# A change to a kernel

A Trainium2 kernel in raw Bass. Each change is traced through the code before it is run; then its result is given, and at the end why.

## The inputs

From the reference program:

~~~python
D_MODEL = 1024
BATCH = 1
SEQ = 512
DEPTH = 2
DEC_BATCH = 1
DEC_SEQ = 32
PAST_LEN = 1024
CHUNK = 64
N_EVEN = (DEPTH + 1) // 2
N_ODD = DEPTH // 2
D_A = D_MODEL // 2
D_B = D_MODEL // 2
CONV_A_WIDTH = 31
POOL_WINDOWS = (2, 4, 8, 16)
N_POOL_GROUPS = len(POOL_WINDOWS)
D_POOL_GROUP = D_B // N_POOL_GROUPS
POOL_BUF = max(POOL_WINDOWS) - 1
D_IN_EVEN = 2 * D_A + D_B
D_C = D_MODEL
CONV_C_WIDTH = 3
PEER_HEADS = 8
PEER_NKEYS = 128
PEER_EXPERTS = PEER_NKEYS * PEER_NKEYS
PEER_TOPK = 16
PEER_DQ = 256
PEER_DHALF = PEER_DQ // 2
PEER_BLOCK = 128
N_MOD = 6
EPS = 1e-6
kernel_name = 'hybrid_conv_pool_peer_stream_step'
~~~

The reference program's inputs, by name, type and shape:

~~~text
x_prompt: float32 [1, 512, 1024]
x_sample: float32 [1, 32, 1024]
state_conv_a: float32 [1, 1, 30, 512]
state_pool_b: float32 [1, 1, 15, 512]
state_conv_c: float32 [1, 1, 2, 1024]
c_prompt: float32 [1, 1024]
c_sample: float32 [1, 1024]
norm_mix_g: float32 [2, 1024]
norm_ffn_g: float32 [2, 1024]
w_ada: float32 [2, 1024, 6144]
b_ada: float32 [2, 6144]
w_in_even: float32 [1, 1024, 1536]
dw_a: float32 [1, 31, 512]
db_a: float32 [1, 512]
ln_a_g: float32 [1, 512]
ln_a_b: float32 [1, 512]
w_pool: float32 [1, 4, 128, 128]
pool_scale: float32 [1, 512]
w_out_even: float32 [1, 1024, 1024]
w_in_odd: float32 [1, 1024, 3072]
dw_c: float32 [1, 3, 1024]
w_out_odd: float32 [1, 1024, 1024]
peer_wq: float32 [2, 1024, 2048]
peer_k1: float32 [2, 8, 128, 128]
peer_k2: float32 [2, 8, 128, 128]
peer_u: float32 [2, 16384, 1024]
peer_v: float32 [2, 16384, 1024]
final_g: float32 [1024]
~~~

## The kernel

This version passes the check below. Parts that the changes do not touch are left out, as marked.

~~~python
from contextlib import ExitStack, contextmanager
import numpy as np
import concourse.bass as bass
from concourse import mybir
ALU = mybir.AluOpType
ACT = mybir.ActivationFunctionType
AX = mybir.AxisListType
F32 = mybir.dt.float32
F16 = mybir.dt.float16
U32 = mybir.dt.uint32
P = 128
D = 1024
KD = D // P
LAYERS = 2
NP_, NS_ = 512, 32
T = NP_ + NS_
HALF = T // 2
# ... lines 18 to 22 left out
HEADS, NKEYS, TOPK = 8, 128, 16
# ... lines 24 to 26 left out
SLOT = 4096
RING = 4
PAIRS = 4
# ... lines 30 to 35 stand in the diff
FRONT = tuple(ADA_SLOTS + IN_SLOTS[l] + OUT_SLOTS + Q_SLOTS for l in range(LAYERS))
EA_PAD, EB_PAD, EC_PAD = WA - 1, PB, WC - 1
EA_W, EB_W, EC_W = T + 2 * EA_PAD, T + 2 * EB_PAD, T + 2 * EC_PAD
# ... lines 39 to 46 left out
class Count:
    def __init__(self, n=0):
        self.n, self.turns = n, []
    def at(self, ahead=0):
        value = self.n + ahead
        for turn, per in self.turns:
            value = turn * per + value
        return value
    def over(self, by):
        value = self.n // by
        for turn, per in self.turns:
            value = turn * (per // by) + value
        return value
@contextmanager
def loop(eng, times, *steps):
    with eng.Fori(0, times) as turn:
        starts = [c.n for c, _ in steps]
        for c, per in steps:
            c.turns.append((turn, per))
        yield turn
        for (c, per), start in zip(steps, starts):
            c.turns.pop()
            assert c.n - start == per, (c.n - start, per)
            c.n = start + per * times
class Walk:
    def __init__(self):
        self.use, self.act, self.dve = Count(), Count(), Count()
    def take(self, reader, n=1):
        self.use.n += n
        (self.act if reader == "act" else self.dve).n += n
        return self.use.n - 1
    def steps(self, act=0, dve=0):
# ... lines 79 to 85 stand in the diff
        last += [use + 4 * (s + 1) for s in range(IN_SLOTS[l])]
        use += 4 * IN_SLOTS[l]
        act += (12, 16)[l]
        if l == 0:
# ... lines 90 to 111 stand in the diff
        def sem(name):
            return ctx.enter_context(nc.semaphore(name))
        X = sb("X", [P, KD, T])
        H = sb("H", [P, KD, T])
        ACCF = sb("ACC", [P, KD * T])
        ACC = ACCF[:, :].rearrange("p (k t) -> p k t", k=KD)
        Z = ACC
        ring = sb("ring", [P, RING, SLOT])
# ... lines 120 to 128 left out
        scale = sb("scale", [P, LAYERS, 2, KD, 2])
# ... lines 130 to 133 left out
        def part(at, *shape, dt=F32):
            n = int(np.prod(shape))
            assert at + n <= 18176, at + n
            v = arena[:, at:at + n]
            if dt is not F32:
                v = v.bitcast(dt)
            names = "abcd"[:len(shape)]
            if len(shape) > 1:
                sizes = {k: s for k, s in zip(names, shape)}
                v = v.rearrange(f"p ({' '.join(names)}) -> p {' '.join(names)}", **sizes)
            return v
# ... lines 145 to 148 left out
        EB = part(2416, KA, EB_W)
# ... lines 150 to 152 left out
        PL = part(11360, KA, T)
        SG = part(13536, 2, T)
        PT = part(14624, 2, EB_W)
# ... lines 156 to 159 left out
        CAND = part(8704, HEADS, TOPK * TOPK)
        GG = part(8704, TOPK, P)
# ... lines 162 to 168 left out
        ROWS = part(17152, SUB, P)
# ... lines 170 to 172 left out
        IF = small[:, 512:768].rearrange("p (j h k) -> p j h k", j=2, h=HEADS)
        C8 = small[:, 768:896].rearrange("p (h k) -> p h k", h=HEADS)
# ... lines 175 to 186 stand in the diff
        mm_done = sem("mm_done")
        act_read = sem("act_read")
        dve_read = sem("dve_read")
        consts_made, pads_made, c_in = sem("consts_made"), sem("pads_made"), sem("c_in")
        c_sigmoid, cact_ready, mod_ready = sem("c_sigmoid"), sem("cact_ready"), sem("mod_ready")
        x_ready, sq_ready, std_ready, xn_ready, h_ready = (sem(x) for x in "x_ready sq_ready std_ready xn_ready h_ready".split())
        glu_ready, pooled, conv_ready, centered, ln_sig, z_ready = (
            sem(x) for x in "glu_ready pooled conv_ready centered ln_sig z_ready".split())
# ... lines 195 to 203 stand in the diff
        SEG = ((0, NP_, 0), (NP_, T, 1))
        mod_at = {"sh1": 0, "sc1": 1, "g1": 2, "sh2": 3, "sc2": 4, "g2": 5}
# ... lines 206 to 208 left out
        M1, M2 = (0, 1, 3, 5), (2, 4, 6, 7)
        STEPS = T // STEP
        PASSES = ((0, 0), (0, 1), (1, 0))
        def ps(u, n=T):
            return PS[:, u % PAIRS, 0:n]
        def ps_halves(u):
            return PS[:, u % PAIRS, :].rearrange("p (b c) -> p b c", b=2)[:, :, 0:HALF]
        block = ctx.enter_context(nc.Block())
        @block.sync
# ... lines 218 to 279 stand in the diff
            sp.wait_ge(y_out, 16 * KD)
# ... lines 281 to 287 stand in the diff
                if last[pair] is not None:
                    who, value = last[pair]
                    pe.wait_ge(act_read if who == "act" else dve_read, value)
                u = w.take(reader)
                last[pair] = (reader, (w.act if reader == "act" else w.dve).at())
                return u
            def drained():
                for who, count in ((act_read, w.act), (dve_read, w.dve)):
                    if count.n:
                        pe.wait_ge(who, count.at())
            def from_turn_before(reader):
                count = w.act if reader == "act" else w.dve
                for i in range(PAIRS):
                    last[(w.use.n + i) % PAIRS] = (reader, count.at(i - PAIRS + 1))
# ... lines 302 to 317 left out
            def column_sums(src, chunks, semaphore, value, gap=0):
                u = begin("dve")
                for k in range(chunks):
                    pe.wait_ge(semaphore, value + k)
                    for a, b, s in SEG:
                        mm = pe.matmul(ps(u)[:, a:b], ones[:, :], src[:, k, a + s * gap:b + s * gap],
                                       start=(k == 0), stop=(k == chunks - 1))
                mm.then_inc(mm_done, 1)
            def ada_slots():
                for _ in range(4):
                    wt = slot_ready()
                    u = begin("dve")
                    for m in range(4):
                        for k in range(KD):
# ... lines 332 to 337 stand in the diff
                ada_slots()
                drained()
                with loop(pe, ADA_SLOTS // 4 - 1, *w.steps(dve=4), (slot, 4)):
# ... lines 341 to 344 left out
                project(IN_SLOTS[l], H, ["act"] * 12 if l == 0 else ["act"] * 16 + ["dve"] * 8,
                        lambda k: pe.wait_ge(h_ready, 2 * KD * l + k + 1))
                if l == 0:
                    pe.wait_ge(pool_in, 16)
                    for g in range(KA):
                        pe.wait_ge(pooled, g + 1)
                        u = begin("act")
                        for a, b, _ in SEG:
                            mm = pe.matmul(ps(u)[:, a:b], wpool[:, g, :], PL[:, g, a:b], start=True, stop=True)
# ... lines 354 to 359 left out
                else:
                    project(OUT_SLOTS, Z, ["dve"] * 8, lambda k: pe.wait_ge(z_ready, KA + k + 1))
                column_sums(H, KD, sq_ready, NORM[2 * l + 1] + 1)
                project(Q_SLOTS, H, ["act"] * NQ, lambda k: pe.wait_ge(h_ready, 2 * KD * l + KD + k + 1))
                pe.wait_ge(keys_in, 16 * (l + 1))
                pe.wait_ge(act_read, w.act.at())
                for t in range(5):
                    n = P if t < 4 else NS_
                    for j in range(2):
                        u = begin("dve")
                        for q in range(8):
# ... lines 371 to 376 stand in the diff
                        for a in range(4):
                            mm = pe.transpose(ps(u, 512)[:, a * P:(a + 1) * P], GG[:, 4 * j + a, :], ident[:, :])
                        mm.then_inc(mm_done, 1)
                    for j in range(2):
                        u = begin("act")
                        pe.transpose(ps(u, P), IF[:, j, :, :].rearrange("p h k -> p (h k)"), ident[:, :]).then_inc(mm_done, 1)
                    drained()
                    with loop(pe, 4 if t < 4 else 1, *w.steps(act=8), (sub, 4)):
# ... lines 385 to 387 left out
                        for which, s in ORDER:
                            u = begin("act")
                            if which == 1:
                                pe.wait_ge(bd_ready, sub.at(s + 1))
                                pe.wait_ge(o2_ready, sub.at(s + 1))
                                for i in range(SUB):
                                    mm = pe.matmul(ps(u, 1024)[:, i * P:(i + 1) * P],
                                                   BD[:, i, :, :].rearrange("p h k -> p (h k)"), O2[:, i, :],
                                                   start=True, stop=True)
                            else:
                                pe.wait_ge(o1_ready, sub.at(s + 1))
                                pe.wait_ge(act_read, r_count[s])
                                for i in range(SUB):
                                    mm = pe.matmul(ps(u, 1024)[:, i * P:(i + 1) * P], ROWS[:, i, :], O1[:, s % 2, i, :],
                                                   start=True, stop=True)
                            mm.then_inc(mm_done, 1)
# ... lines 404 to 442 stand in the diff
            def squares(src, dst, chunks, semaphore, value):
                for k in range(chunks):
                    act.wait_ge(semaphore, value + k)
                    act.activation(dst[:, k, :], src[:, k, :], ACT.Square).then_inc(sq_ready, 1)
            def root():
                w.take("dve")
                act.wait_ge(dve_read, w.dve.at())
                act.activation(stat[:, 1, :], stat[:, 0, :], ACT.Sqrt).then_inc(std_ready, 1)
            def modulate(l, which):
                sh = mod_at["sh1" if which == 0 else "sh2"] * KD
                for k in range(KD):
                    act.wait_ge(xn_ready, NORM[2 * l + which] + k + 1)
                    for a, b, s in SEG:
                        ins = act.activation(H[:, k, a:b], H[:, k, a:b], ACT.Identity,
                                             scale=scale[:, l, which, k, s:s + 1], bias=mod[:, l, sh + k, s:s + 1])
# ... lines 458 to 465 left out
            for l in range(LAYERS):
# ... lines 467 to 510 left out
                else:
# ... lines 512 to 514 left out
                    for c in range(2 * KD):
# ... lines 516 to 518 left out
                        else:
                            for a, b, s in SEG:
                                ins = act.copy(EC[:, c - KD, a + EC_PAD * (1 + s):b + EC_PAD * (1 + s)], ps(u)[:, a:b])
                            ins.then_inc(act_read, 1)
                    w.take("dve", KD)
                    act.wait_ge(dve_read, w.dve.at())
                    store_state(out_cp, EC[:, :, NP_:NP_ + EC_PAD])
                    store_state(out_cs, EC[:, :, EC_W - EC_PAD:EC_W])
                w.take("dve", KD)
# ... lines 528 to 543 stand in the diff
                        act.copy(GT[:, 4 * j:4 * j + 4, :].rearrange("p a t -> p (a t)"), ps(u, 512)).then_inc(act_read, 1)
# ... lines 545 to 550 stand in the diff
                            if which == 1:
                                act.wait_ge(mm_done, w.use.at(start - w.use.n + (M2[s - 1] + 1 if s else 0)))
                                u = next_use()
                                act.copy(ROWS.rearrange("p t k -> p (t k)"), ps(u, 1024)).then_inc(act_read, 1)
                            else:
                                if s % 2 == 0:
                                    act.wait_ge(g_written[s // 2], body.at() * 16)
                                u = next_use()
                                dst = stage[:, s // 2, :, SUB * (s % 2):SUB * (s % 2) + SUB, :]
# ... lines 560 to 594 stand in the diff
        def _(pool):
            w, sub = Walk(), Count()
            steps = 0
            def link(ins):
# ... lines 599 to 601 left out
                pool.wait_ge(pool_step, steps)
# ... lines 603 to 618 left out
            for l in range(LAYERS):
# ... lines 620 to 643 left out
                else:
# ... lines 645 to 648 left out
                    w.take("dve", KD)
                w.take("dve", KD + 1)
# ... lines 651 to 657 stand in the diff
                        for s in range(4):
                            tok = bass.ds(turn * STEP + SUB * s, SUB)
                            pool.wait_ge(mm_done, w.use.at(M1[s - 1] + 1 if s else -2))
                            pool.tensor_tensor(BD, GT[:, :, tok].rearrange("p a t -> p t a").unsqueeze(2)
                                               .to_broadcast([P, SUB, HEADS, TOPK]),
                                               head_mask[:, :].unsqueeze(1).unsqueeze(3).to_broadcast([P, SUB, HEADS, TOPK]),
# ... lines 664 to 680 stand in the diff
                return w.take("dve")
# ... lines 682 to 720 left out
            for l in range(LAYERS):
# ... lines 722 to 786 left out
                else:
# ... lines 788 to 791 left out
                    for c in range(KD):
# ... lines 793 to 808 left out
                        for a, b, s in SEG:
                            o = EC_PAD * s
                            ins = dve.tensor_tensor(Z[:, c, a:b], YO[:, c, a + o:b + o], BG[:, c, a:b], ALU.mult)
                        ins.then_inc(z_ready, 1)
# ... lines 813 to 819 stand in the diff
                    def score(q):
# ... lines 821 to 838 left out
                    shape = [P, HEADS, TOPK, TOPK]
# ... lines 840 to 845 left out
                    for h in range(HEADS):
                        ins = dve.match_replace(ZAP[:, h, :], C8[:, h, 0:8], CAND[:, h, :], NEG)
# ... lines 848 to 853 stand in the diff
                    dve.tensor_copy(IF.rearrange("p j h k -> p h j k"), I16)
# ... lines 855 to 857 left out
                    dve.wait_ge(exped, t + 1)
# ... lines 859 to 861 left out
                    for h in range(HEADS):
# ... lines 863 to 869 stand in the diff
                        for s in range(4):
                            tok = bass.ds(turn * STEP + SUB * s, SUB)
                            dve.wait_ge(mm_done, w.use.at(M1[s - 1] + 1 if s else -2))
# ... lines 873 to 875 left out
                            dve.wait_ge(mm_done, w.use.at((-1, 0, 3, 5)[s]))
                            dve.tensor_tensor(O1[:, s % 2, :, :], iota[:, :].unsqueeze(1).to_broadcast([P, SUB, P]),
                                              IT[:, 0, tok].unsqueeze(2).to_broadcast([P, SUB, P]),
# ... lines 879 to 925 stand in the diff
            for k in range(KD):
                dve.scalar_tensor_tensor(out=H[:, k, :], in0=X[:, k, :], scalar=vecs("final_g")[:, k:k + 1],
                                         in1=stat[:, 2, :], op0=ALU.mult, op1=ALU.mult).then_inc(y_ready, 1)
def kernel(**inputs):
# ... lines 930 to 973 left out
    outs = {"y": (P, KD, T), "new_ap": (P, KA, EA_PAD), "new_as": (P, KA, EA_PAD), "new_bp": (P, KA, EB_PAD),
            "new_bs": (P, KA, EB_PAD), "new_cp": (P, KD, EC_PAD), "new_cs": (P, KD, EC_PAD)}
# ... lines 976 to 982 stand in the diff
        a = np.asarray(a)
        return np.ascontiguousarray(a.transpose(2, 1, 0).reshape(a.shape[2], -1))
# ... lines 985 to 987 left out
~~~

## The check

Each version is built for the chip and then run in the instruction-level simulator with its race detector on. The run must end, and the outputs must be finite and agree with the reference within bounds. A version can fail by a data race, a semaphore race, a deadlock, NaN or inf, wrong values, a read of memory that it has not written, or a refusal by the build. The simulator fills memory that was never written with NaN and refuses most reads of bytes that still belong to an earlier tile.

## Change 1, to the kernel above

~~~diff
--- before.py
+++ after.py
@@ -30,6 +30,8 @@
 U_SCALE, W_SCALE = 32.0, 16.0
 GROUPS = NKEYS // 4
 BODIES = GROUPS // 2
+AHEAD = 10
+TILES = 5
 SUB = 8
 STEP = 32
 ADA_SLOTS, IN_SLOTS, OUT_SLOTS, Q_SLOTS = 12, (3, 6), 2, 4
@@ -79,7 +81,7 @@
         return (self.use, act + dve), (self.act, act), (self.dve, dve)
 def _schedule():
     use = act = 0
-    last, gate_act, expert_use, expert_act = [], [], [], []
+    last, residual, gate_act, expert_use, expert_act, expert_end = [], [], [], [], [], []
     for l in range(LAYERS):
         last += [use + s + 1 for s in range(ADA_SLOTS)]
         use += ADA_SLOTS + 1
@@ -90,22 +92,25 @@
             use += KA + 2
             act += KA
         last += [use + 4 * (s + 1) for s in range(OUT_SLOTS)]
-        use += 4 * OUT_SLOTS + 1
+        use += 4 * OUT_SLOTS
+        residual.append(use - act)
+        use += 1
         last += [use + 4 * (s + 1) for s in range(Q_SLOTS)]
         use += NQ
         act += NQ
         gate_act.append(act)
-        use += 5 * 8 + (T // STEP) * 8
-        act += 5 * 6 + (T // STEP) * 8
+        use += TILES * 16 + (T // STEP) * 8
+        act += TILES * 14 + (T // STEP) * 8
         expert_use.append(use)
         expert_act.append(act)
-        use += 12 * GROUPS
-        act += 4 * GROUPS
-    return last, gate_act, expert_use, expert_act
-LAST_USE, GATE_ACT, EXPERT_USE, EXPERT_ACT = _schedule()
+        use += 8 * AHEAD + 12 * (GROUPS - AHEAD)
+        act += 4 * (GROUPS - AHEAD)
+        expert_end.append(use)
+    return last, residual, gate_act, expert_use, expert_act, expert_end
+LAST_USE, RESIDUAL, GATE_ACT, EXPERT_USE, EXPERT_ACT, EXPERT_END = _schedule()
 TILE_LINKS = 11
 def build(nc, xT, vectors, state_a, state_b, state_c, w_pool, keys, front_w, U, V,
-          out_y, out_ap, out_as, out_bp, out_bs, out_cp, out_cs, gates_dram):
+          out_y, out_ap, out_as, out_bp, out_bs, out_cp, out_cs, gates_dram, act_dram, x_dram):
     with ExitStack() as ctx:
         def sb(name, shape, dt=F32):
             return ctx.enter_context(nc.sbuf_tensor(name, shape, dt))
@@ -175,12 +180,14 @@
         ZS = small[:, 896:904]
         RZ = small[:, 904:912]
         stage = ACCF[:, 0:4096].rearrange("p (s g t e) -> p s g t e", s=2, g=BODIES, t=16)
-        H16 = part(0, KD * T).bitcast(F16).rearrange("p (s k t) -> p s k t", s=2, k=KD)
+        H16 = X[:, :, :].rearrange("p k t -> p (k t)").bitcast(F16).rearrange("p (s k t) -> p s k t", s=2, k=KD)
+        ahead = H[:, :, :].rearrange("p (a j) t -> p a j t", a=2)
+        AB = part(0, 2, 4, T)
         GB = arena[:, 4352:4352 + 2 * T * 8]
         WT = part(13056, 2 * 4 * T).bitcast(F16).rearrange("p (g s j t) -> p g s j t", g=2, s=2, j=4)
         AG = stat[:, 0:2, :]
-        raw = {"U": ring[:, 0, :], "V": ring[:, 1, :]}
-        parts = {x: ring[:, 2 + i, :].bitcast(F16).rearrange("p (s n) -> p s n", s=2) for i, x in enumerate("UV")}
+        raw = [ring[:, i, :] for i in range(2)]
+        parts = [ring[:, 2 + i, :].bitcast(F16).rearrange("p (s n) -> p s n", s=2) for i in range(2)]
         PS = ctx.enter_context(nc.psum_tensor("PS", [P, PAIRS, 1024], F32))
         vec_in, x_in, state_in, pool_in, keys_in = (sem(x) for x in "vec_in x_in state_in pool_in keys_in".split())
         slot_in = [sem(f"slot_in{i}") for i in range(RING)]
@@ -195,9 +202,12 @@
         shifted, exped, gates_ready = sem("shifted"), sem("exped"), sem("gates_ready")
         bd_ready, o1_ready, o2_ready = sem("bd_ready"), sem("o1_ready"), sem("o2_ready")
         g_written = [sem(f"g_written{i}") for i in range(2)]
-        raw_in = {x: sem(f"{x}_in") for x in "UV"}
-        high_made = {x: sem(f"{x}_high_made") for x in "UV"}
-        split = {x: sem(f"{x}_split") for x in "UV"}
+        raw_in = [sem(f"raw_in{i}") for i in range(2)]
+        high_made = [sem(f"high_made{i}") for i in range(2)]
+        split = [sem(f"split{i}") for i in range(2)]
+        act_stored = [sem(f"act_stored{i}") for i in range(2)]
+        act_in = [sem(f"act_in{i}") for i in range(2)]
+        x_stored, x_back = sem("x_stored"), sem("x_back")
         h_high, h_split, wf_ready, w_high = sem("h_high"), sem("h_split"), sem("wf_ready"), sem("w_high")
         g_in, w_ready, acc_zero = sem("g_in"), sem("w_ready"), sem("acc_zero")
         dve_step, pool_step, y_ready, y_out, state_out = (sem(x) for x in "dve_step pool_step y_ready y_out state_out".split())
@@ -218,62 +228,100 @@
         def _(sp):
             def load(f):
                 if f == FRONT[0] + (-FRONT[0]) % RING or f == FRONT[0] + (1 - FRONT[0]) % RING:
-                    sp.wait_ge(split["UV"[f % RING]], GROUPS)
+                    sp.wait_ge(split[f % RING], GROUPS)
                 elif FRONT[0] <= f < FRONT[0] + RING:
-                    sp.wait_ge(mm_done, EXPERT_USE[0] + 12 * GROUPS)
+                    sp.wait_ge(mm_done, EXPERT_END[0])
                 elif f >= RING:
                     sp.wait_ge(mm_done, LAST_USE[f - RING])
                 sp.dma_start(ring[:, f % RING, :], front_w[f]).then_inc(slot_in[f % RING], 16)
-            def load_raw(x, src):
-                sp.dma_start(raw[x], src).then_inc(raw_in[x], 16)
+            def load_raw(lane, source, l, group, n):
+                if n is not None:
+                    sp.wait_ge(split[lane], n)
+                src = source[l, group] if isinstance(group, int) else \
+                    source[l, bass.ds(group, 1)].rearrange("o p n -> (o p) n")
+                sp.dma_start(raw[lane], src).then_inc(raw_in[lane], 16)
             sp.dma_start(vec[:, :], vectors).then_inc(vec_in, 16)
             sp.dma_start(X[:, :, :], xT).then_inc(x_in, 16)
             f = 0
             view = gates_dram.rearrange("p g t e -> g p (t e)")
             for s in range(2):
                 sp.sem_inc(g_written[s], 16)
+                sp.sem_inc(act_stored[s], 16)
             for l in range(LAYERS):
                 while f < sum(FRONT[:l + 1]):
                     load(f)
                     f += 1
                     if f == sum(FRONT[:l]) + ADA_SLOTS:
                         sp.dma_start(keyT[:, :, :], keys[l]).then_inc(keys_in, 16)
-                for i, x in enumerate("UV"):
-                    sp.wait_ge(mm_done, LAST_USE[max(k for k in range(f) if k % RING == i)])
-                    load_raw(x, (U, V)[i][l, 0])
-                def spill(tile, step, bodies):
+                sp.wait_ge(dve_read, RESIDUAL[l])
+                sp.dma_start(x_dram, X[:, :, :].rearrange("p k t -> p (k t)")).then_inc(x_stored, 16)
+                for lane in range(2):
+                    sp.wait_ge(mm_done, LAST_USE[max(k for k in range(f) if k % RING == lane)])
+                    load_raw(lane, U, l, lane, None)
+                def gate_tile(tile, n_steps):
+                    last_tile = isinstance(tile, int)
+                    for lane in range(2):
+                        load_raw(lane, V if last_tile else U, l, lane if last_tile else tile * 2 + (2 + lane),
+                                 tile + (l * GROUPS + 1))
+                    for lane in range(2):
+                        sp.wait_ge(act_read, tile * 46 + (GATE_ACT[l] + 4 * lane + 4))
+                        at = tile * 2 + lane
+                        dst = act_dram[:, at, :] if last_tile else act_dram[:, bass.ds(at, 1), :].rearrange("p o n -> p (o n)")
+                        sp.dma_start(dst, ahead[:, lane, :, :].rearrange("p j t -> p (j t)")).then_inc(act_stored[lane], 16)
+                    if last_tile:
+                        spill(tile, 0)
+                    else:
+                        with sp.Fori(0, n_steps) as step:
+                            spill(tile, step)
+                def spill(tile, step):
                     for s in range(2):
-                        sp.wait_ge(act_read, step * 8 + tile * 38 + (GATE_ACT[l] + 6 + M2[2 * s + 1] + 1))
+                        sp.wait_ge(act_read, tile * 46 + step * 8 + (GATE_ACT[l] + 14 + M2[2 * s + 1] + 1))
                         sp.dma_start(gates_dram[:, :, bass.ds(tile * P + step * STEP + 16 * s, 16), :],
                                      stage[:, s, :, :, :]).then_inc(g_written[s], 16)
-                with sp.Fori(0, 4) as tile:
-                    with sp.Fori(0, 4) as step:
-                        spill(tile, step, 4)
-                spill(4, 0, 1)
+                with sp.Fori(0, TILES - 1) as tile:
+                    gate_tile(tile, P // STEP)
+                gate_tile(TILES - 1, 1)
                 for s in range(2):
                     sp.wait_ge(g_written[s], 16 * ((l + 1) * STEPS + 1))
+                    sp.wait_ge(act_stored[s], 16 * ((l + 1) * TILES + 1))
                 sp.wait_ge(mm_done, EXPERT_USE[l])
                 sp.wait_ge(act_read, EXPERT_ACT[l])
                 for k in range(2):
                     if k:
                         sp.wait_ge(g_in, 16 * (l * BODIES + k))
                     sp.dma_start(GB[:, k * T * 8:(k + 1) * T * 8], view[k]).then_inc(g_in, 16)
+                    sp.dma_start(AB[:, k, :, :].rearrange("p j t -> p (j t)"), act_dram[:, k, :]).then_inc(act_in[k], 16)
+                def next_g(body, static=False):
+                    sp.wait_ge(w_ready, body * 8 + (l * NKEYS + 10))
+                    sp.wait_ge(g_in, body * 16 + 16 * (l * BODIES + 2))
+                    if isinstance(body, int):
+                        dst, src = GB[:, (body % 2) * T * 8:(body % 2 + 1) * T * 8], view[body + 2]
+                    else:
+                        dst = GB[:, bass.ds((body % 2) * (T * 8), T * 8)]
+                        src = view[bass.ds(body + 2, 1)].rearrange("o p n -> (o p) n")
+                    sp.dma_start(dst, src).then_inc(g_in, 16)
+                with sp.Fori(0, AHEAD // 2 - 1) as body:
+                    for lane in range(2):
+                        group = body * 2 + (2 + lane)
+                        load_raw(lane, V, l, group, body + (l * GROUPS + TILES + 1))
+                        sp.wait_ge(w_ready, body * 8 + (l * NKEYS + 4 * lane + 4 + 2))
+                        sp.dma_start(AB[:, lane, :, :].rearrange("p j t -> p (j t)"),
+                                     act_dram[:, bass.ds(group, 1), :].rearrange("p o n -> p (o n)")).then_inc(act_in[lane], 16)
+                    next_g(body)
+                for lane in range(2):
+                    load_raw(lane, (U, V)[lane], l, AHEAD, l * GROUPS + AHEAD)
+                next_g(AHEAD // 2 - 1)
                 def groups(body, n):
                     for k in range(n):
-                        for x, src in (("U", U), ("V", V)):
-                            sp.wait_ge(split[x], body * 2 + (l * GROUPS + k + 1))
-                            if isinstance(body, int):
-                                load_raw(x, src[l, 2 * body + k + 1])
-                            else:
-                                load_raw(x, src[l, bass.ds(body * 2 + (k + 1), 1)].rearrange("o p n -> (o p) n"))
-                with sp.Fori(0, BODIES - 2) as body:
+                        for lane in range(2):
+                            load_raw(lane, (U, V)[lane], l, body * 2 + (k + 1), body * 2 + (l * GROUPS + k + 1))
+                with sp.Fori(AHEAD // 2, BODIES - 2) as body:
                     groups(body, 2)
-                    sp.wait_ge(w_ready, body * 8 + (l * NKEYS + 10))
-                    sp.wait_ge(g_in, body * 16 + 16 * (l * BODIES + 2))
-                    sp.dma_start(GB[:, bass.ds((body % 2) * (T * 8), T * 8)],
-                                 view[bass.ds(body + 2, 1)].rearrange("o p n -> (o p) n")).then_inc(g_in, 16)
+                    next_g(body)
                 groups(BODIES - 2, 2)
                 groups(BODIES - 1, 1)
+                sp.wait_ge(mm_done, EXPERT_END[l] - KD)
+                sp.dma_start(X[:, :, :].rearrange("p k t -> p (k t)"), x_dram).then_inc(x_back, 16)
             for k in range(KD):
                 sp.wait_ge(y_ready, k + 1)
                 sp.dma_start(out_y[:, k, :], H[:, k, :]).then_inc(y_out, 16)
@@ -281,7 +329,7 @@
             sp.wait_ge(state_out, 16 * 6)
         @block.tensor
         def _(pe):
-            w, slot, wts, sub, group = Walk(), Count(), Count(2), Count(), Count()
+            w, slot, wts, sub, lanes = Walk(), Count(), Count(2), Count(), (Count(), Count())
             last = [None] * PAIRS
             def begin(reader):
                 pair = w.use.n % PAIRS
@@ -332,6 +380,33 @@
                             mm = pe.matmul(ps(u)[:, 2 * m:2 * m + 2], wt[:, k * 512 + m * P:k * 512 + (m + 1) * P],
                                            cact[:, k, :], start=(k == 0), stop=(k == KD - 1))
                     mm.then_inc(mm_done, 1)
+            def u_group(lane):
+                pe.wait_ge(split[lane], lanes[lane].at(1))
+                for j in range(4):
+                    u = begin("act")
+                    for k in range(KD):
+                        for n, (pu, ph) in enumerate(PASSES):
+                            for half in range(2):
+                                mm = pe.matmul(ps_halves(u)[:, half, :], parts[lane][:, pu, k * 512 + j * P:k * 512 + (j + 1) * P],
+                                               H16[:, ph, k, half * HALF:(half + 1) * HALF],
+                                               start=(k == n == 0), stop=(k == KD - 1 and n == 2))
+                    mm.then_inc(mm_done, 1)
+                lanes[lane].n += 1
+            def v_group(lane, grp):
+                pe.wait_ge(split[lane], lanes[lane].at(1))
+                for c in range(KD):
+                    u = begin("dve")
+                    for j in range(4):
+                        if c == 0:
+                            pe.wait_ge(w_ready, wts.at(j + 1))
+                        for n, (pv, pw) in enumerate(PASSES):
+                            for half in range(2):
+                                mm = pe.matmul(ps_halves(u)[:, half, :], parts[lane][:, pv, j * D + c * P:j * D + (c + 1) * P],
+                                               WT[:, grp, pw, j, half * HALF:(half + 1) * HALF],
+                                               start=(j == n == 0), stop=(j == 3 and n == 2))
+                    mm.then_inc(mm_done, 1)
+                wts.n += 4
+                lanes[lane].n += 1
             pe.wait_ge(consts_made, CONSTS)
             pe.wait_ge(cact_ready, 1)
             for l in range(LAYERS):
@@ -371,6 +446,9 @@
                             mm = pe.matmul(PS[0:n, u % PAIRS, q * P:(q + 1) * P], QT[:, 8 * j + q, t * P:t * P + n],
                                            keyT[:, 8 * j + q, :], start=True, stop=True)
                         mm.then_inc(mm_done, 1)
+                    pe.wait_ge(h_split, KD * (l + 1))
+                    for lane in range(2):
+                        u_group(lane)
                     pe.wait_ge(gates_ready, l * 5 + t + 1)
                     for j in range(4):
                         u = begin("act")
@@ -404,39 +482,21 @@
                         sub.n += 4
                     from_turn_before("act")
                 drained()
-                pe.wait_ge(h_split, KD * (l + 1))
-                with loop(pe, BODIES, *w.steps(act=8, dve=16), (group, 2), (wts, 8)):
+                with loop(pe, AHEAD // 2, *w.steps(dve=16), (lanes[0], 1), (lanes[1], 1), (wts, 8)):
                     from_turn_before("dve")
                     for grp in range(2):
-                        pe.wait_ge(split["U"], group.at(1))
-                        for j in range(4):
-                            u = begin("act")
-                            for k in range(KD):
-                                for n, (pu, ph) in enumerate(PASSES):
-                                    for half in range(2):
-                                        mm = pe.matmul(ps_halves(u)[:, half, :], parts["U"][:, pu, k * 512 + j * P:k * 512 + (j + 1) * P],
-                                                       H16[:, ph, k, half * HALF:(half + 1) * HALF],
-                                                       start=(k == n == 0), stop=(k == KD - 1 and n == 2))
-                            mm.then_inc(mm_done, 1)
-                        pe.wait_ge(split["V"], group.at(1))
-                        for c in range(KD):
-                            u = begin("dve")
-                            for j in range(4):
-                                if c == 0:
-                                    pe.wait_ge(w_ready, wts.at(j + 1))
-                                for n, (pv, pw) in enumerate(PASSES):
-                                    for half in range(2):
-                                        mm = pe.matmul(ps_halves(u)[:, half, :], parts["V"][:, pv, j * D + c * P:j * D + (c + 1) * P],
-                                                       WT[:, grp, pw, j, half * HALF:(half + 1) * HALF],
-                                                       start=(j == n == 0), stop=(j == 3 and n == 2))
-                            mm.then_inc(mm_done, 1)
-                        wts.n += 4
-                        group.n += 1
+                        v_group(grp, grp)
+                drained()
+                with loop(pe, BODIES - AHEAD // 2, *w.steps(act=8, dve=16), (lanes[0], 2), (lanes[1], 2), (wts, 8)):
+                    from_turn_before("dve")
+                    for grp in range(2):
+                        u_group(0)
+                        v_group(1, grp)
                 from_turn_before("dve")
             column_sums(H, KD, sq_ready, NORM[4] + 1)
         @block.scalar
         def _(act):
-            w, sub, body, wts, group = Walk(), Count(), Count(1), Count(2), Count()
+            w, sub, body, wts, lanes = Walk(), Count(), Count(1), Count(2), (Count(), Count())
             def next_use():
                 act.wait_ge(mm_done, w.use.at(1))
                 return w.take("act")
@@ -528,16 +588,38 @@
                 squares(X, H, KD, dve_read, w.dve.at(1 - KD))
                 root()
                 modulate(l, 1)
+                act.wait_ge(x_stored, 16 * (l + 1))
+                for k in range(KD):
+                    act.wait_ge(h_ready, 2 * KD * l + KD + k + 1)
+                    act.copy(H16[:, 0, k, :], H[:, k, :]).then_inc(h_high, 1)
                 act.wait_ge(state_out, (64, 96)[l])
                 for c in range(NQ):
                     u = next_use()
                     act.copy(QT[:, c, :], ps(u)).then_inc(act_read, 1)
-                def tile_and_steps(t, steps):
+                def high(lane, scale):
+                    lanes[lane].n += 1
+                    act.wait_ge(raw_in[lane], lanes[lane].at() * 16)
+                    act.wait_ge(mm_done, w.use.at())
+                    act.activation(parts[lane][:, 0, :], raw[lane], ACT.Copy, scale=scale).then_inc(high_made[lane], 1)
+                def gelu(dst):
+                    u = next_use()
+                    act.activation(dst.rearrange("p (b c) -> p b c", b=2), ps_halves(u), ACT.Gelu_apprx_tanh,
+                                   scale=1.0 / U_SCALE).then_inc(act_read, 1)
+                def tile_and_steps(t, steps, last_tile=False):
                     before = w.use.at()
                     w.take("dve", 2)
-                    act.wait_ge(shifted, t + 1)
-                    flat = CAND.rearrange("p h k -> p (h k)")
-                    act.activation(flat, flat, ACT.Exp).then_inc(exped, 1)
+                    act.wait_ge(act_stored[0], t * 16 + 16)
+                    for j in range(4):
+                        gelu(ahead[:, 0, j, :])
+                    if not last_tile:
+                        high(0, U_SCALE)
+                    act.wait_ge(act_stored[1], t * 16 + 16)
+                    for j in range(4):
+                        if j == 2:
+                            act.wait_ge(shifted, t + 1)
+                            flat = CAND.rearrange("p h k -> p (h k)")
+                            act.activation(flat, flat, ACT.Exp).then_inc(exped, 1)
+                        gelu(ahead[:, 1, j, :])
                     act.wait_ge(mm_done, before)
                     for j in range(4):
                         u = next_use()
@@ -545,6 +627,8 @@
                     for j in range(2):
                         u = next_use()
                         act.copy(IT[:, j, :], ps(u, P)).then_inc(act_read, 1)
+                    if not last_tile:
+                        high(1, U_SCALE)
                     with loop(act, steps, *w.steps(act=8), (sub, 4), (body, 1)):
                         start = w.use.n
                         for which, s in ORDER:
@@ -560,35 +644,36 @@
                                 act.copy(dst, ps(u, 1024).rearrange("p (t g e) -> p g t e", t=SUB, e=8)).then_inc(act_read, 1)
                         sub.n += 4
                         body.n += 1
-                with loop(act, 4, (w.use, 40), (w.act, 38), (w.dve, 2), (sub, 16), (body, 4)) as turn:
-                    tile_and_steps(turn + 5 * l, 4)
-                act.wait_ge(mm_done, w.use.at(2))
-                for k in range(KD):
-                    act.copy(H16[:, 0, k, :], H[:, k, :]).then_inc(h_high, 1)
-                tile_and_steps(5 * l + 4, 1)
-                def high(x, ahead, scale):
-                    act.wait_ge(raw_in[x], group.at(1 + ahead) * 16)
-                    act.wait_ge(mm_done, w.use.at())
-                    act.activation(parts[x][:, 0, :], raw[x], ACT.Copy, scale=scale).then_inc(high_made[x], 1)
-                act.wait_ge(mm_done, w.use.at())
-                act.wait_ge(gates_ready, 5 * (l + 1))
-                high("U", 0, U_SCALE)
+                for lane in range(2):
+                    high(lane, U_SCALE)
+                with loop(act, TILES - 1, (w.use, 48), (w.act, 46), (w.dve, 2), (sub, 16), (body, 4),
+                          (lanes[0], 1), (lanes[1], 1)) as turn:
+                    tile_and_steps(turn + TILES * l, 4)
+                tile_and_steps(TILES * l + TILES - 1, 1, True)
+                high(0, 1.0)
+                with loop(act, AHEAD // 2 - 1, *w.steps(dve=16), (lanes[0], 1), (lanes[1], 1)):
+                    for lane in (1, 0):
+                        high(lane, 1.0)
+                        w.take("dve", KD)
+                high(1, 1.0)
+                w.take("dve", KD)
+                high(0, U_SCALE)
+                w.take("dve", KD)
+                wts.n += 4 * AHEAD
                 def expert_body(groups_ahead):
                     for grp in range(2):
-                        high("V", 0, 1.0)
+                        high(1, 1.0)
                         for j in range(4):
-                            u = next_use()
                             act.wait_ge(w_ready, wts.at(j - 1))
-                            act.activation(AG[:, j % 2, :].rearrange("p (b c) -> p b c", b=2), ps_halves(u),
-                                           ACT.Gelu_apprx_tanh, scale=1.0 / U_SCALE).then_inc(act_read, 1)
+                            gelu(AG[:, j % 2, :])
                         wts.n += 4
                         if grp < groups_ahead:
-                            high("U", 1, U_SCALE)
+                            high(0, U_SCALE)
                         w.take("dve", KD)
-                        group.n += 1
-                with loop(act, BODIES - 1, *w.steps(act=8, dve=16), (wts, 8), (group, 2)):
+                with loop(act, BODIES - AHEAD // 2 - 1, *w.steps(act=8, dve=16), (wts, 8), (lanes[0], 2), (lanes[1], 2)):
                     expert_body(2)
                 expert_body(1)
+            act.wait_ge(x_back, 16 * LAYERS)
             squares(X, H, KD, x_ready, KD + 1)
             root()
         @block.gpsimd
@@ -651,7 +736,7 @@
                 w.take("act", NQ)
                 def tile_and_steps(steps):
                     w.take("dve", 2)
-                    w.take("act", 6)
+                    w.take("act", 14)
                     transposed = w.act.at()
                     with loop(pool, steps, *w.steps(act=8), (sub, 4)) as turn:
                         pool.wait_ge(act_read, transposed)
@@ -664,17 +749,17 @@
                                                ALU.mult).then_inc(bd_ready, 1)
                         w.take("act", 8)
                         sub.n += 4
-                with loop(pool, 4, (w.use, 40), (w.act, 38), (w.dve, 2), (sub, 16)):
+                with loop(pool, 4, (w.use, 48), (w.act, 46), (w.dve, 2), (sub, 16)):
                     tile_and_steps(4)
                 tile_and_steps(1)
                 for s in range(2):
                     pool.wait_ge(g_written[s], 16 * ((l + 1) * STEPS + 1))
                 pool.memset(ACCF[:, :], 0.0).then_inc(acc_zero, 1)
-                w.take("act", 8 * BODIES)
-                w.take("dve", 16 * BODIES)
+                w.take("act", 4 * (GROUPS - AHEAD))
+                w.take("dve", 8 * GROUPS)
         @block.vector
         def _(dve):
-            w, step, sub, group, wf = Walk(), Count(), Count(), Count(), Count()
+            w, step, sub, lanes, wf = Walk(), Count(), Count(), (Count(), Count()), Count()
             carried = [0]
             def next_use():
                 dve.wait_ge(mm_done, w.use.at(1))
@@ -813,7 +898,16 @@
                 residual(l, "g1", False)
                 norm_x((3, 5)[l])
                 w.take("act", NQ)
-                def tile_and_steps(t, steps):
+                for k in range(KD):
+                    dve.wait_ge(h_high, l * KD + k + 1)
+                    dve.tensor_tensor(H16[:, 1, k, :], H[:, k, :], H16[:, 0, k, :], ALU.subtract).then_inc(h_split, 1)
+                def low(lane, scale):
+                    lanes[lane].n += 1
+                    dve.wait_ge(high_made[lane], lanes[lane].at())
+                    dve.scalar_tensor_tensor(out=parts[lane][:, 1, :], in0=raw[lane], scalar=scale, in1=parts[lane][:, 0, :],
+                                             op0=ALU.mult, op1=ALU.subtract).then_inc(split[lane], 1)
+                def tile_and_steps(t, steps, last_tile=False):
+                    low(1, U_SCALE)
                     settle(mm_done, w.use.at())
                     uu = [next_use(), next_use()]
                     settle(mm_done, w.use.at())
@@ -848,6 +942,8 @@
                     link(ins)
                     dve.tensor_tensor(CAND, CAND, C8[:, :, 0:1].to_broadcast([P, HEADS, TOPK * TOPK]),
                                       ALU.subtract).then_inc(shifted, 1)
+                    if not last_tile:
+                        low(0, U_SCALE)
                     for h in range(HEADS):
                         ins = dve.max(C8[:, h, 8:16], ZAP[:, h, :])
                     link(ins)
@@ -863,7 +959,7 @@
                         ins = dve.tensor_scalar(GG[:, :, h * TOPK:(h + 1) * TOPK], ZAP[:, h, :].rearrange("p (a b) -> p a b", a=TOPK),
                                                 RZ[:, h:h + 1], None, ALU.mult)
                     ins.then_inc(gates_ready, 1)
-                    w.take("act", 6)
+                    w.take("act", 14)
                     transposed = w.act.at()
                     with loop(dve, steps, *w.steps(act=8), (sub, 4)) as turn:
                         dve.wait_ge(act_read, transposed)
@@ -879,47 +975,72 @@
                                               ALU.is_equal).then_inc(o1_ready, 1)
                         w.take("act", 8)
                         sub.n += 4
-                with loop(dve, 4, (w.use, 40), (w.act, 38), (w.dve, 2), (sub, 16), (step, TILE_LINKS)) as turn:
-                    tile_and_steps(turn + 5 * l, 4)
-                tile_and_steps(5 * l + 4, 1)
-                for k in range(KD):
-                    dve.wait_ge(h_high, l * KD + k + 1)
-                    dve.tensor_tensor(H16[:, 1, k, :], H[:, k, :], H16[:, 0, k, :], ALU.subtract).then_inc(h_split, 1)
+                low(0, U_SCALE)
+                with loop(dve, TILES - 1, (w.use, 48), (w.act, 46), (w.dve, 2), (sub, 16), (step, TILE_LINKS),
+                          (lanes[0], 1), (lanes[1], 1)) as turn:
+                    tile_and_steps(turn + TILES * l, 4)
+                tile_and_steps(TILES * l + TILES - 1, 1, True)
+                def gates_of(body):
+                    at = slice((body % 2) * T * 8, (body % 2 + 1) * T * 8) if isinstance(body, int) else \
+                        bass.ds((body % 2) * (T * 8), T * 8)
+                    return GB[:, at].rearrange("p (t e) -> p t e", e=8)
+                def weigh(a, gate, grp, j):
+                    wf.n += 1
+                    dve.tensor_tensor(a, a, gate, ALU.mult).then_inc(wf_ready, 1)
+                    dve.wait_ge(wf_ready, wf.at())
+                    dve.tensor_scalar(WT[:, grp, 0, j, :], a, W_SCALE, None, ALU.mult).then_inc(w_high, 1)
+                    dve.wait_ge(w_high, wf.at())
+                    dve.scalar_tensor_tensor(out=WT[:, grp, 1, j, :], in0=a, scalar=W_SCALE, in1=WT[:, grp, 0, j, :],
+                                             op0=ALU.mult, op1=ALU.subtract).then_inc(w_ready, 1)
+                def add(c):
+                    dve.wait_ge(dve_read, w.dve.at(1 - KD))
+                    u = next_use()
+                    acc = ACC[:, c, :].rearrange("p (b c) -> p b c", b=2)
+                    dve.tensor_tensor(acc, ps_halves(u), acc, ALU.add).then_inc(dve_read, 1)
+                def add_and_prepare(body, lane, scale, more=True):
+                    done = w.use.at()
+                    for c in range(KD):
+                        add(c)
+                        if c == 0:
+                            low(lane, scale)
+                        if more and c in (1, 3, 5, 6):
+                            j = (1, 3, 5, 6).index(c)
+                            if j == 0:
+                                dve.wait_ge(act_in[lane], act_turn(body, lane))
+                                dve.wait_ge(g_in, (body + (1 - lane)) * 16 + 16 * (l * BODIES + 1))
+                                dve.wait_ge(mm_done, done)
+                            weigh(AB[:, lane, j, :], gates_of(body + (1 - lane))[:, :, 4 * lane + j], lane, j)
+                def act_turn(body, lane):
+                    return (body + (2 - lane)) * 16 + 16 * l * (AHEAD // 2)
+                low(0, 1.0)
                 dve.wait_ge(acc_zero, l + 1)
-                def low(x, ahead, scale):
-                    dve.wait_ge(high_made[x], group.at(1 + ahead))
-                    dve.scalar_tensor_tensor(out=parts[x][:, 1, :], in0=raw[x], scalar=scale, in1=parts[x][:, 0, :],
-                                             op0=ALU.mult, op1=ALU.subtract).then_inc(split[x], 1)
-                low("U", 0, U_SCALE)
+                dve.wait_ge(act_in[0], 16 * (l * (AHEAD // 2) + 1))
+                dve.wait_ge(g_in, 16 * (l * BODIES + 1))
+                for j in range(4):
+                    weigh(AB[:, 0, j, :], gates_of(0)[:, :, j], 0, j)
+                with loop(dve, AHEAD // 2 - 1, *w.steps(dve=16), (wf, 8), (lanes[0], 1), (lanes[1], 1)) as turn:
+                    add_and_prepare(turn, 1, 1.0)
+                    add_and_prepare(turn, 0, 1.0)
+                add_and_prepare(AHEAD // 2 - 1, 1, 1.0)
+                add_and_prepare(AHEAD // 2 - 1, 0, U_SCALE, False)
                 def expert_body(turn, groups_ahead):
                     dve.wait_ge(g_in, turn * 16 + 16 * (l * BODIES + 1))
-                    g = (GB[:, bass.ds((turn % 2) * (T * 8), T * 8)] if not isinstance(turn, int) else
-                         GB[:, (turn % 2) * (T * 8):(turn % 2 + 1) * (T * 8)]).rearrange("p (t e) -> p t e", e=8)
+                    g = gates_of(turn)
                     for grp in range(2):
-                        low("V", 0, 1.0)
-                        dve.wait_ge(mm_done, w.use.at(-12))
+                        low(1, 1.0)
+                        dve.wait_ge(mm_done, w.use.at(-8))
                         for j in range(4):
                             w.take("act")
                             dve.wait_ge(act_read, w.act.at())
-                            wf.n += 1
-                            ag = AG[:, j % 2, :]
-                            dve.tensor_tensor(ag, ag, g[:, :, 4 * grp + j], ALU.mult).then_inc(wf_ready, 1)
-                            dve.wait_ge(wf_ready, wf.at())
-                            dve.tensor_scalar(WT[:, grp, 0, j, :], ag, W_SCALE, None, ALU.mult).then_inc(w_high, 1)
-                            dve.wait_ge(w_high, wf.at())
-                            dve.scalar_tensor_tensor(out=WT[:, grp, 1, j, :], in0=ag, scalar=W_SCALE, in1=WT[:, grp, 0, j, :],
-                                                     op0=ALU.mult, op1=ALU.subtract).then_inc(w_ready, 1)
+                            weigh(AG[:, j % 2, :], g[:, :, 4 * grp + j], grp, j)
                         if grp < groups_ahead:
-                            low("U", 1, U_SCALE)
-                        group.n += 1
+                            low(0, U_SCALE)
                         for c in range(KD):
-                            dve.wait_ge(dve_read, w.dve.at(1 - KD))
-                            u = next_use()
-                            acc = ACC[:, c, :].rearrange("p (b c) -> p b c", b=2)
-                            dve.tensor_tensor(acc, ps_halves(u), acc, ALU.add).then_inc(dve_read, 1)
-                with loop(dve, BODIES - 1, *w.steps(act=8, dve=16), (wf, 8), (group, 2)) as turn:
-                    expert_body(turn, 2)
+                            add(c)
+                with loop(dve, BODIES - AHEAD // 2 - 1, *w.steps(act=8, dve=16), (wf, 8), (lanes[0], 2), (lanes[1], 2)) as turn:
+                    expert_body(turn + AHEAD // 2, 2)
                 expert_body(BODIES - 1, 1)
+                dve.wait_ge(x_back, 16 * (l + 1))
                 dve.wait_ge(dve_read, w.dve.at())
                 residual(l, "g2", True)
             inverse_root(6, D)
@@ -976,7 +1097,8 @@
     nc = _bacc.Bacc("TRN2", target_bir_lowering=False, num_devices=1)
     args = [nc.dram_tensor(k, v.shape, F32, kind="ExternalInput").ap() for k, v in arrays.items()]
     args += [nc.dram_tensor(k, shape, F32, kind="ExternalOutput").ap() for k, shape in outs.items()]
-    args.append(nc.dram_tensor("gates_dram", (P, BODIES, T, 8), F32, kind="Internal").ap())
+    scratch = {"gates_dram": (P, BODIES, T, 8), "act_dram": (P, AHEAD, 4 * T), "x_dram": (P, KD * T)}
+    args += [nc.dram_tensor(k, shape, F32, kind="Internal").ap() for k, shape in scratch.items()]
     build(nc, *args)
     r = _run(nc, [arrays], core_ids=[0]).results[0]
     def rows(a):
~~~

### Trace

1. Hunks in order.
 - Constants: AHEAD=10, TILES=5.
 - `_schedule`: RESIDUAL, EXPERT_END, 16 uses per tile, 8 uses for the first ten expert groups.
 - Buffers: H16 moves onto X, `ahead` lies on H, AB takes arena 0..4352, raw/parts become lanes on ring slots 0-1 and 2-3.
 - Semaphores: lanes of raw_in, high_made, split; new act_stored, act_in, x_stored, x_back.
 - SP: X spill and reload, activation spill, AB loads, new raw order.
 - PE: `u_group` in each tile, a V-only loop of 5, then a loop of 11.
 - ACT: H16 high copy moved earlier, GELUs per tile, new `high` order.
 - Pool: counts only.
 - DVE: split moved, `low` per lane, `weigh`, `add_and_prepare`.
 - Host: two DRAM scratch tensors.

2. Schedule. A tile has 2 scores, 8 U uses, 4+2 transposes: 16, of which 14 are ACT. T//STEP=17, so ACT gets 5*14+17*8=206; the readers count 4*46+14+8=206. The expert phase has 80+12*22=344 uses, of which 88 ACT and 256 DVE; pool takes 4*22 and 8*32, the same. Pair numbering keeps its parity, since 16, 24 and 48 are multiples of 4.

3. Does H16 overwrite an X still needed? SP waits `dve_read, RESIDUAL[l]`, and use minus act is the DVE count after the eight OUT uses. `squares(X, H, KD, dve_read, ...)` ties that count to the X chunks. H16[:,0,k] lands on X chunk k//2, so `norm_x` must have read that chunk first. ACT runs all of `modulate` first, which waits `xn_ready` for every k, and then waits `x_stored, 16*(l+1)`. Both are met before the first copy.

4. X coming back. SP waits `EXPERT_END[l] - KD`; the last eight uses are V, so all U matmuls, the readers of H16, are done. The Trainium skill, on TensorE, says matmuls complete in program order. DVE waits `x_back` before `residual(l, "g2", True)`, and ACT waits it before the final squares. In layer 1 the x_dram store follows RESIDUAL[1], which lies behind DVE's x_back wait. Closed.

5. `ahead` over H. First GELU: PE waits `h_split, KD*(l+1)`, so DVE has finished its subtract from H; the Q matmuls, earlier on PE, are done. Reuse: ACT waits act_stored at t*16+16. t=0 needs 16, which `sp.sem_inc` gives; t=1 needs 32, after one store; t=5 needs 96 = 16+5*16. SP stores after act_read GATE_ACT+4 or +8 plus 46 per tile, which are exactly the four GELUs of each lane. Spills start at +14. Each store follows the ACT wait for the one before, so only one is in flight per semaphore.

6. Raw lanes. Loads per lane in a layer: 1 U, 4 tiles, V 1, V loop 4, group AHEAD 1, then 18+2+1: 32 in all. `split`: the first tile load waits 1, tile 4 waits 5 (lane 0: 1+4 lows; lane 1: five tile starts), V body 0 waits 6, AHEAD waits 10, group 11 waits 11, the last waits 31. These agree with the lows, 5 U + 5 V + 22. At the layer turn `split >= GROUPS` guards slots 0-1, and EXPERT_END[0] guards 2-3. FRONT[0]=21, so f=21 is slot 1 and f=24 slot 0, as the condition names.

7. Can a part be overwritten while PE reads it? `high(0)` in a tile comes after four GELUs, with w.use past lane 0's matmuls; `high(1)` comes after the transposes. In the V loop the first `high(1)` follows the steps, and `high(0)` follows 8 more uses, so group 0 is done before V2 is split. The last `high(0, U_SCALE)` follows group 8, lane 0's last V. `low` waits high_made, so the same wait carries over.

8. Deadlock in a tile? ACT stops on `shifted` at j==2 of lane 1. DVE issues shifted before its `low(0)`, and ACT made that high before j==2. DVE's `low(1)` at tile start needs a high made before the previous tile's steps, whose raw load SP issued at that tile's start. PE needs split[0] and split[1] for the tile, both given by then. No cycle. Before the tiles, ACT waits x_stored before the QT copies; SP's preceding load of f=20 needs only LAST_USE[16], an OUT slot, so Q is not in the loop.

9. AB and gates. SP loads AB after EXPERT_USE and both act_stored totals, 16*(5(l+1)+1). AB ends at 4352, where GB begins; GB ends at 13056, where WT begins. The first weigh, lane 0 group 0, waits act_in[0]=16 and g_in=16. Trip 0: lane 1 waits act_in 16; lane 0 group 2 waits 32 and g_in 32. Body 3: lane 0 group 8 waits 80. Final lane 1, group 9, waits 80. Loads are 1+4=5 per lane. SP reuses AB lane 0 at w_ready 6 and lane 1 at 10, that is 4 and 8 weighs over the base of 2 that `Count(2)` implies; the line making that base is left out. `next_g(0)` waits 10, both groups of body 0 weighed, then fills half 0. Loads of gates: 2+4+1+9=16.

10. WT and AG. In `add_and_prepare`, `done` is the use count before this group's adds, so the previous group, the last user of WT[lane], has finished. `w.use.at(-8)` in `expert_body`: for group 10 it is the end of group 8, exactly what WT[0] needs; for later groups it lies four uses past the old -12, at the previous group's U matmuls, which is stricter and already reached. AG: wts.n is advanced by 40, so j=2 of group 10 waits 2+40+1, the weigh of j=0.

11. V-loop progress. DVE's `low(1)` after add c=0 of group 2b needs ACT's high, which needs group 2b-1 and a raw loaded in the previous body. AB for group 2b+2 waits only weighs of group 2b. `next_g(4)` waits w_ready 42, all ten groups. PE's `drained()` waits the adds of group 9, which DVE reaches through `low(0, U_SCALE)`, whose high needs only group 8. All resolve. PSUM reuse is set by `from_turn_before` after drained; the last four uses of each turn are DVE.

12. Arithmetic and legality. `weigh` does the same product, fp16 high and remainder, with wf_ready and w_high waited on the same engine. Gate column 4*lane+j of body matches group 2*body+lane; act_dram row is tile*2+lane, the same group. DMAs touch SBUF and DRAM only; no SBUF tensor is added. Loop steps match: wf 8, lanes 1/1 and 2/2.

13. The riskiest new access is H16 laid over X. The x_stored wait after `modulate`, and the EXPERT_END - KD wait before reload, close it. No fault is found; the remaining doubt is the unprinted lines and symbolic operands such as `(turn + 5) % 2`. A pass is the forecast.

Verdict before the run: it passes the check (chance of passing: 87 in 100).

### Result

The version passed the check.

## Why change 1 passed

A near version failed with a data race:

~~~text
RaceCondition: Single-core race (core 0)
READ(H) without proper synchronization with prior op WRITE(H) which is Activation instruction #76, but this READ is only synchronized with Activation instructions through #75.
Prior Instruction I-11399 : ACT Activation wait:S[xn_ready]>=13 out=[dt.float32@H_set:[[4352, 128], [1, 512]]] in=[dt.float32@H_set:[[4352, 128], [1, 512]], dt.float32@mod_set+48:[[192, 128], [1, 1]], dt.float32@scale_set+16:[[64, 128], [1, 1]], 0] func=ActivationFunctionType.Identity 
Current Instruction I-11423 : ACT TensorCopy wait:S[x_stored]>=16 out=[dt.float16@X_set:[[8704, 128], [1, 544]]] in=[dt.float32@H_set:[[4352, 128], [1, 544]]]  update:S[h_high]++1
~~~

From that version to this one:

~~~diff
--- before.py
+++ after.py
@@ -591,4 +591,5 @@
                 act.wait_ge(x_stored, 16 * (l + 1))
                 for k in range(KD):
+                    act.wait_ge(h_ready, 2 * KD * l + KD + k + 1)
                     act.copy(H16[:, 0, k, :], H[:, k, :]).then_inc(h_high, 1)
                 act.wait_ge(state_out, (64, 96)[l])
~~~

The copies to H16 now stand right after `modulate(l, 1)`. ACT therefore reads `H[:, k, :]` that ACT itself has just written. Program order on ACT does not satisfy the checker, and `act.wait_ge(x_stored, 16 * (l + 1))` proves only that X has been stored in `x_dram`. It says nothing of the modulated H.

The line that keeps the read right is `act.wait_ge(h_ready, 2 * KD * l + KD + k + 1)` inside the loop. In layer 0 it asks for 9 at k=0 and 16 at k=7, the values PE's Q projection uses for the same chunks. The increment itself is on a left-out line.

The near version differs only by that line. Its message names this pair: I-11399, an Identity activation writing 512 columns of H, and I-11423, the copy, whose only wait is `S[x_stored]>=16`. The read is ordered through Activation #75, while the writer is #76.

In the earlier kernel the same copies came after QT copies and `act.wait_ge(mm_done, w.use.at(2))`; the matmuls counted there had waited for `h_ready`.

The rule comes from the message. The Trainium skill's Vector page points the same way: a same-engine read-after-write was measured stale, once with a ScalarE accumulator output. This pair on a chip is not run.

The trace in hindsight. The forecast was right, but the trace never reached the access that decided it. Step 3 examined the copies only for what they overwrite in X and closed that with `xn_ready` and `x_stored`. It did not ask who orders their read of H after ACT's own writes, and no step quotes the `h_ready` wait. Step 9 rested on a left-out line for the base of 2 in `w_ready`. The pass settles, for the simulator, the doubts of step 13 about unprinted lines and symbolic operands.

To carry over. When a read is moved earlier on the engine that wrote the data, check which wait used to order it behind that write, and that a wait that covers that write, or an explicit drain, now stands before it. A wait for another buffer's transfer does not do this by itself.
